# A change to a kernel

A Trainium2 kernel in Tile for eight cores. Each change is traced through the code before it is run; then its result is given, and at the end why.

## The inputs

From the reference program:

~~~python
D_MODEL = 1024
BATCH = 1
SEQ = 1024
DEPTH = 1
GRID_W = 64
CTX_LEN = 256
HEAD_DIM = 64
NA_HEADS = 8
NA_WIDTH = NA_HEADS * HEAD_DIM
NA_WIN_H = 8
NA_WIN_W = 16
HY_WIDTH = D_MODEL // 2
HY_ORDER = 2
HY_SHORT = 3
HY_EMB = 33
HY_BANDS = (HY_EMB - 1) // 2
HY_FFN = 64
HY_FAST_DECAY = 0.3
HY_SLOW_DECAY = 1.5
HY_TARGET = 1e-2
HY_FILTER_SCALE = 0.008
HY_PROJ = (HY_ORDER + 1) * HY_WIDTH
FFN_HIDDEN = -(-(8 * D_MODEL) // (3 * 256)) * 256
N_MOD = 6
ROPE_THETA = 10000.0
RMS_EPS = 1e-6
NEG_INF = -1e30
IN_SPLITS = (NA_WIDTH, 2 * NA_WIDTH, 3 * NA_WIDTH, 3 * NA_WIDTH + HY_WIDTH,
             3 * NA_WIDTH + 2 * HY_WIDTH, 3 * NA_WIDTH + HY_PROJ, 3 * NA_WIDTH + HY_PROJ + D_MODEL)
IN_WIDTH = 3 * NA_WIDTH + HY_PROJ + 2 * D_MODEL
kernel_name = 'hybrid_na_hyena_dit_block'
_drawn_inputs = setup_float32
def setup_float32(seed: int = 0) -> dict:
    key = jax.random.key(0)
    ks = jax.random.split(key, 32)
    f32 = jnp.float32
    def nrm(k, shape, scale):
        return jax.random.normal(k, shape, f32) * scale
    return {
        'x': nrm(ks[0], (BATCH, SEQ, D_MODEL), 1.0),
        'c': nrm(ks[1], (BATCH, D_MODEL), 1.0),
        'ctx': nrm(ks[2], (BATCH, CTX_LEN, D_MODEL), 1.0),
        'c_ctx': nrm(ks[3], (D_MODEL,), 1.0),
        'w_ada': nrm(ks[4], (DEPTH, D_MODEL, N_MOD * D_MODEL), D_MODEL ** -0.5),
        'b_ada': nrm(ks[5], (DEPTH, N_MOD * D_MODEL), 0.02),
        'norm1_g': 1.0 + nrm(ks[6], (DEPTH, D_MODEL), 0.02),
        'norm2_g': 1.0 + nrm(ks[7], (DEPTH, D_MODEL), 0.02),
        'w_in': nrm(ks[8], (DEPTH, D_MODEL, IN_WIDTH), D_MODEL ** -0.5),
        'na_rpb': nrm(ks[9], (DEPTH, NA_HEADS, 2 * NA_WIN_H - 1, 2 * NA_WIN_W - 1), 0.1),
        'hy_conv_w': nrm(ks[10], (DEPTH, HY_SHORT, HY_PROJ), HY_SHORT ** -0.5),
        'hy_conv_b': nrm(ks[11], (DEPTH, HY_PROJ), 0.02),
        'hy_ffn_w1': nrm(ks[12], (DEPTH, HY_EMB, HY_FFN), HY_EMB ** -0.5),
        'hy_ffn_b1': nrm(ks[13], (DEPTH, HY_FFN), 0.1),
        'hy_ffn_w2': nrm(ks[14], (DEPTH, HY_FFN, HY_FFN), HY_FFN ** -0.5),
        'hy_ffn_b2': nrm(ks[15], (DEPTH, HY_FFN), 0.1),
        'hy_sin_freq': 1.0 + nrm(ks[16], (DEPTH, HY_FFN), 0.05),
        'hy_ffn_w3': nrm(ks[17], (DEPTH, HY_FFN, 2 * HY_ORDER * HY_WIDTH), HY_FILTER_SCALE),
        'hy_bias': nrm(ks[18], (DEPTH, HY_ORDER, HY_WIDTH), 0.2),
        'w_na_o': nrm(ks[19], (DEPTH, NA_WIDTH, D_MODEL), NA_WIDTH ** -0.5),
        'w_hy_o': nrm(ks[20], (DEPTH, HY_WIDTH, D_MODEL), HY_WIDTH ** -0.5),
        'w_out': nrm(ks[21], (DEPTH, D_MODEL, D_MODEL), D_MODEL ** -0.5),
        'ffn_w1': nrm(ks[22], (DEPTH, D_MODEL, FFN_HIDDEN), D_MODEL ** -0.5),
        'ffn_w3': nrm(ks[23], (DEPTH, D_MODEL, FFN_HIDDEN), D_MODEL ** -0.5),
        'ffn_w2': nrm(ks[24], (DEPTH, FFN_HIDDEN, D_MODEL), FFN_HIDDEN ** -0.5),
        'final_g': 1.0 + nrm(ks[25], (D_MODEL,), 0.02),
    }
def setup_float32(seed=0):
    import zlib
    import numpy as np
    out = dict(_drawn_inputs(seed))
    spreads = {}
    factors = {'norm1_g': 3.081, 'norm2_g': 6.051, 'na_rpb': 8.0, 'final_g': 2.835}
    for name, (base, spread) in spreads.items():
        noise = np.random.default_rng([zlib.crc32(name.encode()), seed]).standard_normal(out[name].shape)
        drawn = base * np.exp(spread * noise) if base else spread * noise
        out[name] = __import__('jax').numpy.asarray(drawn.astype(out[name].dtype))
    for name, factor in factors.items():
        out[name] = (out[name] * factor).astype(out[name].dtype)
    return out
def setup_inputs():
    return {k: jnp.asarray(v).astype(jnp.bfloat16) for k, v in setup_float32(0).items()}
~~~

## The kernel

This version passes the check below. Parts that the changes do not touch are left out, as marked.

~~~python
import math
import numpy as np
import ml_dtypes
import concourse.bass as bass
from concourse.libnrt import PhysicalAddress, get_dma_mask_from_physical, logical_to_physical_core_id
from concourse import mybir
F32 = mybir.dt.float32
BF = mybir.dt.bfloat16
ACT = mybir.ActivationFunctionType
ALU = mybir.AluOpType
AX = mybir.AxisListType
NEG = -1e30
NRING = 15
NR2 = 4
GROUPS = [list(range(8))]
COLWIN = (0, 8, 24, 32)
def input_shard_spec():
    return {
        "na_rpb": (None, ("core_a", "core_b", "hbm"), None, None),
        "hy_bias": (None, None, ("core_a", "core_b", "hbm")),
        "w_ada": (None, None, ("core_a", "core_b", "hbm")),
        "b_ada": (None, ("core_a", "core_b", "hbm")),
    }
def _bf(a):
    return np.ascontiguousarray(np.asarray(a, np.float32)).astype(ml_dtypes.bfloat16)
def _constants():
    out = {}
    ident = np.eye(128, dtype=np.float32)
# ... lines 29 to 44 left out
    rows, cols = t // 64, t % 64
# ... lines 46 to 49 left out
    cs = np.concatenate([np.cos(ang), np.sin(ang)], 1)
# ... lines 51 to 60 left out
    L = 1024
# ... lines 62 to 78 left out
    wo = np.pi / 2048 * np.outer(2 * s + 1, 2 * f + 1)
    def blk(m):
        return m.reshape(4, 128, 512).transpose(1, 0, 2)
# ... lines 82 to 86 left out
def kernel(tc, ins, outs):
    nc = tc.nc
    out = outs[0]
    C = {k: nc.inline_tensor(v, name="cst_" + k) for k, v in _constants().items()}
    pid = nc.sync.partition_id()
    from contextlib import ExitStack
    W = {k: ins[k] for k in ins}
# ... lines 94 to 96 left out
    s1p = ExitStack()
    per = es.enter_context(tc.sbuf_pool(name="per", bufs=1))
    wt = es.enter_context(tc.sbuf_pool(name="wt", bufs=NRING))
    ps1 = s1p.enter_context(tc.sbuf_pool(name="ps1", bufs=1))
    def wslot(shape, name, dt=BF):
        return wt.tile(shape, dt, name=name, tag="w")
    dr = es.enter_context(tc.tile_pool(name="dr", bufs=1, space=bass.MemoryType.DRAM))
    def P(shape, dt, name, pool=per, **k):
        return pool.tile(shape, dt, name=name, **k)
    s1 = ExitStack()
    sL0 = ExitStack()
    sA = sL0.enter_context(tc.sbuf_pool(name="sE", bufs=1))
    def dup(ap, n):
        return bass.AP(ap.tensor, ap.offset, [[0, n]] + [list(a) for a in ap.ap])
    ET = mybir.EngineType
    ms_ctx = ExitStack()
    ms_ctx.enter_context(tc.manual_schedule(engines={ET.PE, ET.Activation, ET.DVE, ET.Pool}))
    frow = P([3, 128], BF, "frow", ps1)
    for i, nm in enumerate(("hy_sin_freq", "hy_ffn_b1", "hy_ffn_b2")):
        nc.gpsimd.dma_start(out=frow[i:i + 1, :].rearrange("a (g c) -> a g c", g=2), in_=W[nm][0:1, :].unsqueeze(1).to_broadcast([1, 2, 64]))
    crow = P([16, 128], BF, "crow", ps1)
    nc.sync.dma_start(out=crow[0:8, :], in_=W["c"][0].rearrange("(k p) -> k p", p=128))
    nc.sync.dma_start(out=crow[8:16, :], in_=W["c_ctx"].rearrange("(k p) -> k p", p=128))
    zt = P([66, 1024], BF, "zt", sA)
    nc.sync.dma_start(out=zt[:], in_=C["z"][:, :])
    w1b = P([66, 64], BF, "w1b", sA)
    nc.scalar.dma_start(out=w1b[:], in_=dup(W["hy_ffn_w1"][0], 2))
    w2b = P([128, 64], BF, "w2b", sA)
    nc.scalar.dma_start(out=w2b[:], in_=dup(W["hy_ffn_w2"][0], 2))
    sel = P([128, 384], BF, "sel")
    nc.sync.dma_start(out=sel[:], in_=C["sel"][:, :])
    ident = sel[:, 0:128]
    selqI, selqP = sel[:, 128:192], sel[:, 192:256]
    selkI, selkP = sel[:, 256:320], sel[:, 320:384]
    t1d = dr.tile([64, 736], BF, name="t1d")
    nc.gpsimd.dma_start(out=t1d[:], in_=C["neg"][:, :])
    wads = []
    for h in range(2):
        wads.append(wslot([128, 4, 768], "wad"))
        nc.sync.dma_start(out=wads[h][:], in_=w_ada[:, 4 * h:4 * h + 4, :])
    bad = P([12, 128], BF, "bad", ps1)
    nc.scalar.dma_start(out=bad[:], in_=dup(W["b_ada"][0].rearrange("(b p) -> b p", p=128), 2))
    hyb = P([1, 128], BF, "hyb", sA)
    nc.scalar.dma_start(out=hyb[:], in_=W["hy_bias"].rearrange("a b c -> a (b c)"))
    rows = P([16, 128], BF, "rows", ps1)
    cwr = P([9, 128], BF, "cwr", ps1)
    nc.gpsimd.dma_start(out=rows[0:8, :], in_=W["norm1_g"][0].rearrange("(k p) -> k p", p=128))
    nc.gpsimd.dma_start(out=rows[8:16, :], in_=W["norm2_g"][0].rearrange("(k p) -> k p", p=128))
    xt = []
    xd = W["x"][0].rearrange("(t p) d -> p t d", p=128)
    for h in range(4):
        if h % 2 == 0:
            xh = wslot([128, 4, 1024], "xh")
        nc.sync.dma_start(out=xh[:, 2 * (h % 2):2 * (h % 2) + 2], in_=xd[:, 2 * h:2 * h + 2])
        xt += [xh[:, 2 * (h % 2) + i] for i in range(2)]
    w3b = P([128, 4, 64], BF, "w3b", sA)
    w3d = W["hy_ffn_w3"][0].rearrange("h (a c) -> h a c", a=4)
    for g in range(2):
        nc.sync.dma_start(out=w3b[64 * g:64 * g + 64], in_=w3d[:, :, bass.ds(pid * 64, 64)])
    decay = P([128, 8, 64], F32, "decay", sA)
    nc.sync.dma_start(out=decay[:].rearrange("p a c -> p (a c)"), in_=C["decay"][:, :, :][bass.ds(pid, 1)][0])
    cw9 = W["hy_conv_w"][0].rearrange("j (g n) -> (j g) n", g=3)
    for g in range(2):
        nc.sync.dma_start(out=cwr[:, 64 * g:64 * g + 64], in_=cw9[:, bass.ds(pid * 64, 64)])
    rp = W["na_rpb"][:, :, :, :]
    for c_lo, c_hi in ((0, 8), (8, 16), (16, 32), (32, 48), (48, 57), (57, 64)):
# ... lines 163 to 165 left out
        mid = 8 <= c_lo < 57
        src = bass.AP(rp.tensor, rp.offset + st - c_lo + 15, [[31, 15], [0 if mid else -1, n], [1, 16]])
        dst = bass.AP(t1d.tensor, c_lo * 736 + 4 * 32 + st - c0, [[32, 15], [737 if mid else 736, n], [1, 16]])
        nc.gpsimd.dma_start(out=dst, in_=src)
    mh = P([128, 1], F32, "mh")
    nc.vector.memset(mh[:], -0.5)
    psS = s1.enter_context(tc.psum_pool(name="psS", bufs=2))
    psT = s1.enter_context(tc.psum_pool(name="psT", bufs=2))
    psM = s1.enter_context(tc.psum_pool(name="psM", bufs=2))
    alt = [0]
    def M(shape=(128, 512), dt=F32, name="M"):
        return psM.tile(list(shape), dt, name=name, tag="M")
    def T(shape=(128, 512), dt=F32, name="T"):
        return psT.tile(list(shape), dt, name=name, tag="T")
    def E(shape=(128, 512), dt=F32):
        alt[0] ^= 1
        return M(shape, dt) if alt[0] else T(shape, dt)
    warm = psS.tile([128, 1024], F32, name="warm", tag="S")
    def keep_warm(n):
        for i in range(n):
            nc.tensor.matmul(warm[:, 0:384], ident, sel[:], start=True, stop=True)
    idf = P([128, 128], F32, "idf")
    nc.vector.tensor_copy(idf[:], ident)
    keep_warm(4)
    p1 = M()
    for g in range(2):
        nc.tensor.matmul(p1[64 * g:64 * g + 64, :], w1b[:], zt[:, 512 * g:512 * g + 512], start=True, stop=True)
    pt = T([128, 28], BF)
    vec = P([128, 28], F32, "vec")
    nc.tensor.transpose(pt[:, 0:3], frow[:], ident[0:3, 0:3])
    nc.vector.tensor_copy(vec[:, 25:28], pt[:, 0:3])
    frq = P([128, 3], F32, "frq", sA)
    nc.vector.tensor_scalar(frq[:, 0:1], vec[:, 25:26], 1.0 / (2 * math.pi), None, ALU.mult)
    for i in range(2):
        nc.vector.tensor_tensor(out=frq[:, 1 + i:2 + i], in0=frq[:, 0:1], in1=vec[:, 26 + i:27 + i], op=ALU.mult)
    pc0 = T([128, 16], BF)
    nc.tensor.transpose(pc0[:, 0:16], crow[:], ident[0:16, 0:16])
    sil = P([128, 16], F32, "sil")
    nc.scalar.activation(sil[:], pc0[:, 0:16], ACT.Silu)
    MAGIC = 12582912.0
    SC = 6.283185
    def sin_layer(ps, i, name):
        u = P([128, 512], F32, "su", sA)
        nc.vector.tensor_scalar(u[:], ps[:, 0:512], frq[:, 0:1], frq[:, 1 + i:2 + i], ALU.mult, ALU.add)
        r = P([128, 512], F32, "sr", sA)
        nc.vector.tensor_scalar(r[:], u[:], MAGIC, MAGIC, ALU.add, ALU.subtract)
        nc.vector.tensor_tensor(out=u[:], in0=u[:], in1=r[:], op=ALU.subtract)
        h = P([128, 512], BF, name, sA)
        nc.scalar.activation(h[:], u[:], ACT.Sin, scale=SC)
        return h
    hid1 = sin_layer(p1, 0, "hid1")
    silq = P([128, 8, 2, 2], BF, "silq")
# ... lines 218 to 222 left out
    for g in range(2):
        gs = slice(64 * g, 64 * g + 64)
        nc.tensor.matmul(p2[gs, :], w2b[gs, :], hid1[gs, :], start=True, stop=True)
    hid2 = sin_layer(p2, 1, "hid2")
    keep_warm(2)
# ... lines 228 to 233 left out
    mcol = P([128, 2, 6], F32, "mcol")
    nc.vector.tensor_tensor(out=mcol[:].rearrange("p v b -> p b v"), in0=pm[:, :, 0:2], in1=mlo[:], op=ALU.add)
    pmr = T([12, 128])
    nc.tensor.transpose(pmr[:, 0:128], mcol[:].rearrange("p v b -> p (v b)"), idf[:])
    mr = P([12, 128], F32, "mr", ps1)
    nc.vector.tensor_tensor(out=mr[:], in0=pmr[:, 0:128], in1=bad[:], op=ALU.add)
    wqk = wslot([128, 8, 6, 64], "wqk")
    nc.vector.tensor_copy(wqk[0:12, 0, 0, 0:1], mr[:, 0:1])
    wv = w_in[:, :, 0:3072].rearrange("p k (s n) -> p k s n", s=6)
    for sl in range(6):
        nc.sync.dma_start(out=wqk[:, :, sl, :], in_=wv[:, :, sl, bass.ds(pid * 64, 64)])
    rope = wslot([128, 2048], "rope", F32)
    nc.sync.dma_start(out=rope[:], in_=C["rope"][:, :])
# ... lines 247 to 263 left out
    for half in range(2):
        for b in range(4):
            d0 = 4 if half == 0 else 0
            src = bass.AP(t1d.tensor, 16 * b * 736 + d0 * 32, [[32, 8], [736, 16], [1, 384]])
            nc.sync.dma_start(out=Bt[:, half * 4 + b, :], in_=src)
    fi = wslot([128, 2, 4, 512], "fi")
    nc.sync.dma_start(out=fi[:], in_=C["fi"][:, :].rearrange("p (a b n) -> p a b n", a=2, b=4))
    xo = P([128, 1024], BF, "xo")
    nc.sync.dma_start(out=xo[:], in_=W["x"][0][bass.ds(pid * 128, 128), :])
    junkA = P([128, 1024], BF, "junkA", sA)
    junkV = P([128, 1024], BF, "junkV", sA)
    def stat(x_, act):
        ss = sA.tile([128, 1], F32, name="ss", tag="ss", bufs=12)
        if act:
            nc.scalar.activation(junkA[:], x_, ACT.Square, accum_out=ss[:])
        else:
            nc.vector.scalar_tensor_tensor(junkV[:], x_, 1.0, x_, ALU.mult, ALU.mult, accum_out=ss[:])
        ms = sA.tile([128, 1], F32, name="ms", tag="ms", bufs=12)
        nc.gpsimd.tensor_scalar(ms[:], ss[:], 1.0 / 1024, 1e-6, ALU.mult, ALU.add)
        rs = sA.tile([128, 1], F32, name="rs", tag="rs", bufs=12)
        nc.gpsimd.tensor_tensor(out=rs[:], in0=ms[:], in1=mh[:], op=ALU.pow)
        return rs
    hTs = [wslot([128, 8, 512], "hT") for _ in range(2)]
    rss = {}
    def scale(i):
        nc.vector.tensor_scalar(xt[i], xt[i], rss[i][:], None, ALU.mult)
    def trans(i, act):
        pT = E([128, 8, 128], BF)
        for k in range(8):
            nc.tensor.transpose(pT[:, k, :], xt[i][:, 128 * k:128 * k + 128], ident)
        o = hTs[i // 4][:, :, 128 * (i % 4):128 * (i % 4) + 128]
        if act:
            nc.scalar.copy(o, pT[:])
        else:
            nc.vector.tensor_copy(o, pT[:])
    rss[0] = stat(xt[0], True)
    rss[1] = stat(xt[1], True)
    mg = P([12, 8, 128], F32, "mg", ps1)
    with tc.collective(replica_groups=GROUPS, shared_outs=[mg[:]], sems=1) as cc:
        inc = cc.remote_dma_broadcast_einops(mg[:], mr[:], remote_sem=cc.sems[0], repeat="R p f -> S p R f")
        cc.wait_inc(cc.sems[0], inc, acquire=[mg[:]])
    rss[2] = stat(xt[2], True)
    scale(0)
    scale(1)
    keep_warm(2)
    for i in range(8):
        if i < 5:
            rss[i + 3] = stat(xt[i + 3], True)
        if 1 <= i < 7:
            scale(i + 1)
        trans(i, i >= 6)
        if i < 7:
            keep_warm(2)
    pt2 = M([128, 26], BF)
    nc.tensor.transpose(pt2[:, 0:16], rows[:], ident[0:16, 0:16])
    nc.tensor.transpose(pt2[:, 16:25], cwr[:], ident[0:9, 0:9])
    nc.vector.tensor_copy(vec[:, 0:25], pt2[:, 0:25])
    pmc = T([128, 8, 12])
    for r in range(8):
        nc.tensor.transpose(pmc[:, r, :], mg[:, r, :], idf[0:12, 0:12])
    modc = P([128, 2, 48], F32, "modc")
    nc.vector.tensor_copy(modc[:].rearrange("p v (i b) -> p i v b", b=6), pmc[:].rearrange("p i (v b) -> p i v b", v=2))
    g1v = vec[:, 0:8]
    aS = P([128, 2, 8], F32, "aS")
    for v in range(2):
        nc.vector.scalar_tensor_tensor(aS[:, v, :], modc[:, v, 8:16], 1.0, g1v, ALU.add, ALU.mult)
    shb = P([128, 2, 8, 2], BF, "shb")
    nc.vector.tensor_copy(shb[:, :, :, 0], modc[:, :, 0:8])
# ... lines 332 to 334 left out
    for k in range(8):
        if k % 2:
            nc.scalar.activation(wqs[:, k, :], wq0[:, k, :], ACT.Copy, scale=aS[:, 0, k:k + 1])
        else:
            nc.vector.tensor_scalar(wqs[:, k, :], wq0[:, k, :], aS[:, 0, k:k + 1], None, ALU.mult)
    keep_warm(6)
    pbi = T([128, 4, 2])
    for g in range(4):
        for k in range(8):
            wsl = wq0[:, k, 128 * g:128 * g + 128] if g < 3 else wq0[:, k, 64:192]
            nc.tensor.matmul(pbi[:, g, :], wsl, shb[:, g // 3, k, :], start=(k == 0), stop=(k == 7))
    pbc = P([128, 5], F32, "pbc")
    blo = P([128, 4], F32, "blo")
    nc.vector.tensor_copy(blo[:], pbi[:, :, 1])
    nc.vector.tensor_tensor(out=pbc[:, 0:4], in0=pbi[:, :, 0], in1=blo[:], op=ALU.add)
    nc.vector.tensor_scalar(pbc[:, 4:5], pbc[:, 0:1], 0.125, None, ALU.mult)
    a2 = P([128, 8], F32, "a2")
    nc.vector.scalar_tensor_tensor(a2[:], modc[:, 0, 32:40], 1.0, vec[:, 8:16], ALU.add, ALU.mult)
    modd = modc[:, 0, 16:48].rearrange("p (m k) -> p m k", m=4)
    hd = P([128, 8, 4, 64], BF, "hd", sA)
    def taps_of(tl):
        par, b = tl // 4, tl % 4
        hf = b // 2
        lo = 256 * (b % 2)
        lhs = hid2[64 * hf:64 * hf + 64, lo:lo + 256].rearrange("h (p two) -> h p two", two=2)[:, :, par]
        ph = E([128, 256])
        nc.tensor.matmul(ph[:, 0:256], lhs, w3b[64 * hf:64 * hf + 64].rearrange("h a c -> h (a c)"), start=True, stop=True)
        nc.vector.tensor_tensor(
            out=hd[:, tl], in0=ph[:, 0:256].rearrange("p (a c) -> p a c", a=4),
            in1=decay[:, tl, :].unsqueeze(1).to_broadcast([128, 4, 64]), op=ALU.mult)
    wkc = P([128, 8, 128], BF, "wkc", sA)
    hcT = P([128, 8, 256], BF, "hcT", sA)
    kvc = P([128, 256], BF, "kvc", ps1)
    vc = P([128, 2, 64], BF, "vc", ps1)
    hTo = P([128, 8, 128], BF, "hTo")
    xon = P([128, 1024], BF, "xon", sA)
    kc = kvc[0:64, :]
    def ctx_a():
        for t2 in range(2):
            rss[8 + t2] = stat(ctxt[t2], True)
        for k in range(8):
            nc.vector.tensor_scalar(wkc[:, k, :], wq0[:, k, 64:192], aS[:, 1, k:k + 1], None, ALU.mult)
    def ctx_b():
        for t2 in range(2):
            nc.vector.tensor_scalar(ctxt[t2], ctxt[t2], rss[8 + t2][:], None, ALU.mult)
    def ctx_c():
        for t2 in range(2):
            pT = E([128, 8, 128], BF)
            for k in range(8):
                nc.tensor.transpose(pT[:, k, :], ctxt[t2][:, 128 * k:128 * k + 128], ident)
            nc.scalar.copy(hcT[:, :, 128 * t2:128 * t2 + 128], pT[:])
    def ctx_d():
        pkc = E([128, 256])
        for k in range(8):
            nc.tensor.matmul(pkc[:, 0:256], wkc[:, k, :], hcT[:, k, :], start=(k == 0), stop=(k == 7))
        nc.scalar.activation(kvc[:], pkc[:, 0:256], ACT.Identity, bias=pbc[:, 3:4])
    def ctx_e():
        pvc = E([128, 2, 64], BF)
        for t2 in range(2):
            nc.tensor.transpose(pvc[:, t2, :], kvc[64:128, 128 * t2:128 * t2 + 128], ident[64:128, 64:128])
        nc.vector.tensor_copy(vc[:], pvc[:])
    def own_a():
        rss[10] = stat(xo[:], True)
    def own_b():
        nc.vector.tensor_scalar(xon[:], xo[:], rss[10][:], None, ALU.mult)
    def own_c():
        pT = E([128, 8, 128], BF)
        for k in range(8):
            nc.tensor.transpose(pT[:, k, :], xon[:, 128 * k:128 * k + 128], ident)
        nc.scalar.copy(hTo[:], pT[:])
# ... lines 405 to 421 left out
    for n in range(2):
        tk = slice(512 * n, 512 * n + 512)
        pS = [psS.tile([128, 2, 512], F32, name="S", tag="S") for _ in range(2)]
# ... lines 425 to 463 left out
    yR = P([128, 8, 128], BF, "yR")
    nc.vector.tensor_copy(yR[:, 0, 0:1], qkc[:, 1023:1024])
    KK = P([128, 2, 2, 2, 4, 64], BF, "KK", ps1)
    for j in range(4):
        pk = E([128, 4, 128])
        for kind, src in enumerate((hs, hm, hs, hm)):
# ... lines 470 to 472 left out
        od = sA.tile([128, 2, 128], F32, name="kod", tag="kod", bufs=2)
# ... lines 474 to 484 left out
    wo = []
# ... lines 486 to 490 left out
    wout = []
# ... lines 492 to 495 left out
    sL0.close()
    sA = s1.enter_context(tc.sbuf_pool(name="sL", bufs=1, reuse_waits="tile"))
    wq = wq0
    zH = P([128, 8, 64], BF, "zH", ps1)
    zX = P([128, 8, 128], BF, "zX", ps1)
    def taps(u_, b, par, j):
        s_ = 256 * b + par + j
        return u_[:, s_:s_ + 256].rearrange("c (p two) -> c p two", two=2)[:, :, 0]
# ... lines 504 to 516 left out
        for dst, sI, sP in ((q_aug, selqI, selqP), (k_aug, selkI, selkP)):
# ... lines 518 to 533 left out
    def long_conv(zin, o, name):
        U = P([128, 2, 2, 4, 64], BF, "U", sA)
# ... lines 536 to 548 left out
        PC = P([128, 2, 2, 256], BF, "PC", sA)
        PS = P([128, 2, 2, 256], BF, "PS", sA)
# ... lines 551 to 553 left out
        Y = P([128, 2, 2, 256], BF, "Y", sA)
        nc.vector.tensor_tensor(out=Y[:, :, 0, :], in0=PC[:, :, 0, :], in1=PS[:, :, 1, :], op=ALU.subtract)
        nc.vector.tensor_tensor(out=Y[:, :, 1, :], in0=PS[:, :, 0, :], in1=PC[:, :, 1, :], op=ALU.add)
        Z = P([128, 2, 2, 4, 64], BF, "Z", sA)
# ... lines 558 to 560 left out
        py = M([128, 8, 64])
# ... lines 562 to 570 left out
    py = long_conv(lambda tl: zH[:, tl, :], 0, "0")
    z1 = P([128, 8, 64], BF, "z1", sA)
    nc.vector.tensor_tensor(out=z1[:], in0=py[:], in1=zX[:, :, 0:64], op=ALU.mult)
    py = long_conv(lambda tl: z1[:, tl, :], 1, "1")
# ... lines 575 to 584 left out
    with tc.collective(replica_groups=GROUPS, shared_outs=[yR[:]], sems=1) as cc:
        inc = cc.remote_dma_broadcast_einops(yR[64:128], yv[:, 1], remote_sem=cc.sems[0], rearrange="R P S F -> S P R F")
        cc.wait_inc(cc.sems[0], inc, acquire=[yR[64:128]])
    def attn_tile(tile_):
        half, cb = tile_ // 4, tile_ % 4
        def qv(t_, n):
            return t_[0:n, 128 * tile_:128 * tile_ + 128]
        S = psS.tile([128, 1024], F32, name="S", tag="S")
        kv = k_aug[:, :].rearrange("d (r c) -> d r c", c=64)[:, 4 * half:4 * half + 12, COLWIN[cb]:COLWIN[cb] + 32]
        nc.tensor.matmul(S[:, 0:384], qv(q_aug, 80), kv, start=True, stop=False)
        nc.tensor.matmul(S[:, 0:384], ident, Bt[:, tile_, :], start=False, stop=True)
        nc.tensor.matmul(S[:, 384:512], qv(qraw, 64), kc[:, 0:128], start=True, stop=True)
        nc.tensor.matmul(S[:, 512:640], qv(qraw, 64), kc[:, 128:256], start=True, stop=True)
        nm = sA.tile([128, 1], F32, name="nm", tag="nm", bufs=3)
        nc.vector.tensor_reduce(out=nm[:], in_=S[:, 0:640], axis=AX.X, op=ALU.max, negate=True)
        Pt = sA.tile([128, 640], BF, name="Pt", tag="Pt", bufs=2)
        sm = sA.tile([128, 1], F32, name="sm", tag="sm", bufs=3)
        nc.scalar.activation(Pt[:], S[:, 0:640], ACT.Exp, bias=nm[:], accum_out=sm[:])
        ri = sA.tile([128, 1], F32, name="ri", tag="ri", bufs=3)
        nc.vector.reciprocal(ri[:], sm[:])
        nc.vector.tensor_scalar(Pt[:], Pt[:], ri[:], None, ALU.mult)
        pT = T([128, 5, 128], BF)
        for i in range(5):
            nc.tensor.transpose(pT[:, i, :], Pt[:, 128 * i:128 * i + 128], ident)
        PT = sA.tile([128, 5, 128], BF, name="PT", tag="PT", bufs=2)
        if tile_ % 2:
            nc.vector.tensor_copy(PT[:], pT[:])
        else:
            nc.scalar.copy(PT[:], pT[:])
        po = T([64, 128])
        for i in range(5):
            lhs = Vw[:, cb * 4 + half + i, :] if i < 3 else vc[:, i - 3, :]
            nc.tensor.matmul(po[:, 0:128], lhs, PT[:, i, :], start=(i == 0), stop=(i == 4))
        dst = yT[:, 0, :].rearrange("d (r c) -> d r c", c=64)[:, 8 * half:8 * half + 8, 16 * cb:16 * cb + 16]
        nc.scalar.copy(dst, po[:, 0:128].rearrange("d (r c) -> d r c", c=16)[:, ::-1])
    for tile_ in range(8):
        attn_tile(tile_)
    yv = yT[:].rearrange("d a (s t) -> d a s t", s=8)
    with tc.collective(replica_groups=GROUPS, shared_outs=[yR[:]], sems=1) as cc:
        inc = cc.remote_dma_broadcast_einops(yR[0:64], yv[:, 0], remote_sem=cc.sems[0], rearrange="R P S F -> S P R F")
        cc.wait_inc(cc.sems[0], inc, acquire=[yR[0:64]])
    xoT = P([128, 8, 128], BF, "xoT")
    px = M([128, 8, 128], BF)
    for k in range(8):
        nc.tensor.transpose(px[:, k, :], xo[:, 128 * k:128 * k + 128], ident)
    nc.vector.tensor_copy(xoT[:], px[:])
    sg = P([128, 16, 128], BF, "sg")
    for g in range(4):
        pg = M([128, 4, 128])
        for c in range(4):
            for k in range(8):
                nc.tensor.matmul(pg[:, c, :], gw[g][:, k, 128 * c:128 * c + 128], hTo[:, k, :], start=(k == 0), stop=(k == 7))
        th = sA.tile([128, 4, 128], BF, name="th", tag="th", bufs=2)
        nc.scalar.activation(th[:], pg[:], ACT.Tanh, scale=0.5)
        nc.vector.tensor_scalar(sg[:, 4 * g:4 * g + 4, :], th[:], 0.5, 0.5, ALU.mult, ALU.add)
    s1.close()
    s1p.close()
    s2 = ExitStack()
    sB = s2.enter_context(tc.sbuf_pool(name="sB", bufs=1, reuse_waits="tile"))
    psB = s2.enter_context(tc.psum_pool(name="psB", bufs=8))
    def B(shape=(128, 512), dt=F32, name="B"):
        return psB.tile(list(shape), dt, name=name, tag="B")
    w1c, w3c, w2c = [], [], []
    wt2 = s2.enter_context(tc.sbuf_pool(name="wt2", bufs=NR2, reuse_waits="tile"))
    nsl = [0]
    def ffn_slot(shape, name):
        nsl[0] += 1
        if 6 < nsl[0] <= 6 + NR2:
            return wt2.tile(shape, BF, name=name, tag="w2")
        return wslot(shape, name)
    w1d = W["ffn_w1"][0].rearrange("(k p) n -> p k n", p=128)
    w3d_ = W["ffn_w3"][0].rearrange("(k p) n -> p k n", p=128)
    for g in range(6):
        n = 512 if g < 5 else 256
        for lst, d in ((w1c, w1d), (w3c, w3d_)):
            t_ = ffn_slot([128, 8, n], "wf")
            nc.sync.dma_start(out=t_[:], in_=d[:, :, 512 * g:512 * g + n])
            lst.append(t_)
    w2d = W["ffn_w2"][0].rearrange("(k p) n -> p k n", p=128)
    for g in range(6):
        n = 4 if g < 5 else 2
        t_ = ffn_slot([128, n, 1024], "w2")
        nc.sync.dma_start(out=t_[:], in_=w2d[:, 4 * g:4 * g + n, :])
        w2c.append(t_)
    fg = P([128, 1024], BF, "fg", sB)
    nc.gpsimd.dma_start(out=fg[:], in_=W["final_g"][:].unsqueeze(0).partition_broadcast(128))
    mT = P([128, 8, 128], BF, "mT", sB)
    for g in range(2):
        pa = B([128, 4, 128])
        pb = B([128, 4, 128])
        for c in range(4):
            for i in range(8):
                nc.tensor.matmul(pa[:, c, :], wo[g][0:64, i, 128 * c:128 * c + 128], yR[0:64, i, :], start=(i == 0), stop=(i == 7))
            for i in range(8):
                nc.tensor.matmul(pb[:, c, :], wo[g][64:128, i, 128 * c:128 * c + 128], yR[64:128, i, :], start=(i == 0), stop=(i == 7))
        ma = sB.tile([128, 4, 128], BF, name="ma", tag="ma", bufs=2)
        mb = sB.tile([128, 4, 128], BF, name="mb", tag="mb", bufs=2)
        nc.vector.tensor_tensor(out=ma[:], in0=pa[:], in1=sg[:, 4 * g:4 * g + 4, :], op=ALU.mult)
        nc.vector.tensor_tensor(out=mb[:], in0=pb[:], in1=sg[:, 8 + 4 * g:12 + 4 * g, :], op=ALU.mult)
        nc.vector.tensor_tensor(out=mT[:, 4 * g:4 * g + 4, :], in0=ma[:], in1=mb[:], op=ALU.add)
    x1T = P([128, 8, 128], F32, "x1T", sB)
    sq = P([128, 8, 128], BF, "sq", sB)
    oneb = P([128, 1], BF, "oneb", sB)
    nc.vector.memset(oneb[:], 1.0)
    ones = P([128, 128], F32, "ones", sB)
    nc.vector.memset(ones[:], 1.0)
    for c in range(8):
        po = B([128, 128])
        for k in range(8):
            nc.tensor.matmul(po[:, 0:128], wout[c // 4][:, k, 128 * (c % 4):128 * (c % 4) + 128], mT[:, k, :], start=(k == 0), stop=(k == 7))
        nc.vector.scalar_tensor_tensor(x1T[:, c, :], po[:, 0:128], modd[:, 0, c:c + 1], xoT[:, c, :], ALU.mult, ALU.add)
        nc.scalar.activation(sq[:, c, :], x1T[:, c, :], ACT.Square)
    pst = B([128, 1])
    for c in range(8):
        nc.tensor.matmul(pst[:, 0:1], sq[:, c, :], oneb[:], start=(c == 0), stop=(c == 7))
    def rstd_of(ps, name):
        ms = P([128, 1], F32, name + "m", sB)
        nc.vector.tensor_scalar(ms[:], ps[:, 0:1], 1.0 / 1024, 1e-6, ALU.mult, ALU.add)
        rs = P([128, 1], F32, name + "r", sB)
        nc.gpsimd.tensor_tensor(out=rs[:], in0=ms[:], in1=mh[:], op=ALU.pow)
        return rs
    rs2 = rstd_of(pst, "n2")
    dg = P([128, 128], F32, "dg", sB)
    nc.vector.tensor_scalar(dg[:], idf[:], rs2[:], None, ALU.mult)
    prb = B([128, 128])
    nc.tensor.matmul(prb[:, 0:128], ones[:], dg[:], start=True, stop=True)
    x1n = P([128, 8, 128], F32, "x1n", sB)
    h2T = P([128, 8, 128], BF, "h2T", sB)
    for hh in range(2):
        sl = slice(4 * hh, 4 * hh + 4)
        nc.vector.tensor_tensor(out=x1n[:, sl, :], in0=x1T[:, sl, :], in1=prb[:, 0:128].unsqueeze(1).to_broadcast([128, 4, 128]), op=ALU.mult)
        for c in range(4 * hh, 4 * hh + 4):
            if c % 2:
                nc.scalar.activation(h2T[:, c, :], x1n[:, c, :], ACT.Identity, bias=modd[:, 1, c:c + 1], scale=a2[:, c:c + 1])
            else:
                nc.vector.tensor_scalar(h2T[:, c, :], x1n[:, c, :], a2[:, c:c + 1], modd[:, 1, c:c + 1], ALU.mult, ALU.add)
    hidT = P([128, 22, 128], BF, "hidT", sB)
    for g in range(6):
        nb = 4 if g < 5 else 2
        pu = B([128, nb, 128])
        pw = B([128, nb, 128])
        for ps, wl in ((pu, w1c), (pw, w3c)):
            for c in range(nb):
                for k in range(8):
                    nc.tensor.matmul(ps[:, c, :], wl[g][:, k, 128 * c:128 * c + 128], h2T[:, k, :], start=(k == 0), stop=(k == 7))
        sl_ = sB.tile([128, 4, 128], BF, name="sl", tag="sl", bufs=2)
        nc.scalar.activation(sl_[:, 0:nb, :], pu[:], ACT.Silu)
        nc.vector.tensor_tensor(out=hidT[:, 4 * g:4 * g + nb, :], in0=pw[:], in1=sl_[:, 0:nb, :], op=ALU.mult)
    x2T = P([128, 8, 128], F32, "x1n", sB)
    sq2 = P([128, 8, 128], BF, "sq", sB)
    pst2 = B([128, 1])
    ptk = [B([128, 4, 128]), B([128, 4, 128])]
    for c in range(8):
        po = B([128, 128])
        for h in range(22):
            nc.tensor.matmul(po[:, 0:128], w2c[h // 4][:, h % 4, 128 * c:128 * c + 128], hidT[:, h, :], start=(h == 0), stop=(h == 21))
        nc.vector.scalar_tensor_tensor(x2T[:, c, :], po[:, 0:128], modd[:, 3, c:c + 1], x1T[:, c, :], ALU.mult, ALU.add)
        nc.scalar.activation(sq2[:, c, :], x2T[:, c, :], ACT.Square)
        nc.tensor.transpose(ptk[c // 4][:, c % 4, :], x2T[:, c, :], idf[:])
    for c in range(8):
        nc.tensor.matmul(pst2[:, 0:1], sq2[:, c, :], oneb[:], start=(c == 0), stop=(c == 7))
    rs3 = rstd_of(pst2, "n3")
    y = P([128, 1024], BF, "y", sB)
    for hh in range(2):
        nc.vector.scalar_tensor_tensor(y[:, 512 * hh:512 * hh + 512], ptk[hh][:].rearrange("p a b -> p (a b)"), rs3[:], fg[:, 512 * hh:512 * hh + 512], ALU.mult, ALU.mult)
    ev = [wslot([128, 4, 1024], "ev") for _ in range(2)]
    for e_ in ev:
        nc.vector.memset(e_[:], 0.0)
    with tc.collective(replica_groups=GROUPS, shared_outs=[ev[0][:], ev[1][:]], sems=1) as cc:
        for arm in tc.SwitchCoreId([mybir.EngineType.Pool], n=256):
            me = arm.logical % 8
            dst = PhysicalAddress.from_phys(logical_to_physical_core_id(arm.logical - me, arm.node_id_4), node_id=arm.node_id_4)
            assert dst.rid == arm.pa.rid
            if me:
                cc.remote_dma(ev[me // 4][:, me % 4, :], y[:], remote_sem=cc.sems[0], pid=dst.pnc, routing_id=dst.rid,
                              dma_engine_mask=get_dma_mask_from_physical(arm.pa.phys, dst.phys))
            else:
                cc.wait_entry_barrier(synchronizes=[])
                tot = 0
                for r in range(1, 8):
                    src = logical_to_physical_core_id(arm.logical + r, arm.node_id_4)
                    tot += get_dma_mask_from_physical(src, arm.pa.phys).bit_count()
                cc.wait_inc(cc.sems[0], tot, acquire=[ev[0][:], ev[1][:]])
    od_ = out[0].rearrange("(r p) d -> p r d", p=128)
    nc.scalar.dma_start(out=od_[:, 0, :], in_=y[:])
    nc.sync.dma_start(out=od_[:, 1:4], in_=ev[0][:, 1:4])
    nc.sync.dma_start(out=od_[:, 4:8], in_=ev[1][:])
    s2.close()
    es.close()
~~~

## The check

Each version is built for the chip and then run in the instruction-level simulator with its race detector on. The run must end, and the outputs must be finite and agree with the reference within bounds. A version can fail by a data race, a semaphore race, a deadlock, NaN or inf, wrong values, a read of memory that it has not written, or a refusal by the build. The simulator fills memory that was never written with NaN and refuses most reads of bytes that still belong to an earlier tile. Tile gives a tile its slot at its first write; tiles of one tag take their slots in the order in which the code first writes them, while other ready work may be reordered; a deadlock over slots is found when the kernel is built.

## Change 1, to the kernel above

~~~diff
--- before.py
+++ after.py
@@ -138,10 +138,11 @@
     nc.scalar.dma_start(out=bad[:], in_=dup(W["b_ada"][0].rearrange("(b p) -> b p", p=128), 2))
     hyb = P([1, 128], BF, "hyb", sA)
     nc.scalar.dma_start(out=hyb[:], in_=W["hy_bias"].rearrange("a b c -> a (b c)"))
-    rows = P([16, 128], BF, "rows", ps1)
+    rows = P([24, 128], BF, "rows", ps1)
     cwr = P([9, 128], BF, "cwr", ps1)
     nc.gpsimd.dma_start(out=rows[0:8, :], in_=W["norm1_g"][0].rearrange("(k p) -> k p", p=128))
     nc.gpsimd.dma_start(out=rows[8:16, :], in_=W["norm2_g"][0].rearrange("(k p) -> k p", p=128))
+    nc.gpsimd.dma_start(out=rows[16:24, :], in_=W["final_g"].rearrange("(k p) -> k p", p=128))
     xt = []
     xd = W["x"][0].rearrange("(t p) d -> p t d", p=128)
     for h in range(4):
@@ -191,7 +192,7 @@
     for g in range(2):
         nc.tensor.matmul(p1[64 * g:64 * g + 64, :], w1b[:], zt[:, 512 * g:512 * g + 512], start=True, stop=True)
     pt = T([128, 28], BF)
-    vec = P([128, 28], F32, "vec")
+    vec = P([128, 36], F32, "vec")
     nc.tensor.transpose(pt[:, 0:3], frow[:], ident[0:3, 0:3])
     nc.vector.tensor_copy(vec[:, 25:28], pt[:, 0:3])
     frq = P([128, 3], F32, "frq", sA)
@@ -314,10 +315,13 @@
         trans(i, i >= 6)
         if i < 7:
             keep_warm(2)
-    pt2 = M([128, 26], BF)
-    nc.tensor.transpose(pt2[:, 0:16], rows[:], ident[0:16, 0:16])
-    nc.tensor.transpose(pt2[:, 16:25], cwr[:], ident[0:9, 0:9])
-    nc.vector.tensor_copy(vec[:, 0:25], pt2[:, 0:25])
+    pt2 = M([128, 34], BF)
+    nc.tensor.transpose(pt2[:, 0:24], rows[:], ident[0:24, 0:24])
+    nc.tensor.transpose(pt2[:, 24:33], cwr[:], ident[0:9, 0:9])
+    nc.vector.tensor_copy(vec[:, 0:16], pt2[:, 0:16])
+    nc.vector.tensor_copy(vec[:, 28:36], pt2[:, 16:24])
+    nc.vector.tensor_copy(vec[:, 16:25], pt2[:, 24:33])
+    fgc = vec[:, 28:36]
     pmc = T([128, 8, 12])
     for r in range(8):
         nc.tensor.transpose(pmc[:, r, :], mg[:, r, :], idf[0:12, 0:12])
@@ -641,9 +645,11 @@
     s1p.close()
     s2 = ExitStack()
     sB = s2.enter_context(tc.sbuf_pool(name="sB", bufs=1, reuse_waits="tile"))
-    psB = s2.enter_context(tc.psum_pool(name="psB", bufs=8))
+    psB = s2.enter_context(tc.psum_pool(name="psB", bufs=4))
     def B(shape=(128, 512), dt=F32, name="B"):
         return psB.tile(list(shape), dt, name=name, tag="B")
+    def K(shape=(128, 512), dt=F32, name="K"):
+        return psB.tile(list(shape), dt, name=name, tag="K")
     w1c, w3c, w2c = [], [], []
     wt2 = s2.enter_context(tc.sbuf_pool(name="wt2", bufs=NR2, reuse_waits="tile"))
     nsl = [0]
@@ -666,108 +672,118 @@
         t_ = ffn_slot([128, n, 1024], "w2")
         nc.sync.dma_start(out=t_[:], in_=w2d[:, 4 * g:4 * g + n, :])
         w2c.append(t_)
-    fg = P([128, 1024], BF, "fg", sB)
-    nc.gpsimd.dma_start(out=fg[:], in_=W["final_g"][:].unsqueeze(0).partition_broadcast(128))
+    HV = (slice(0, 64), slice(64, 128))
+    def bc(ap, n=64):
+        return ap.unsqueeze(2).to_broadcast([128, ap.shape[1], n])
+    onem = P([128, 128], BF, "onem", sB)
+    nc.vector.memset(onem[:], 1.0 / 1024)
+    epst = P([128, 1], F32, "epst", sB)
+    nc.vector.memset(epst[:], 1e-6)
+    g2f = P([128, 8], F32, "g2f", sB)
+    nc.gpsimd.tensor_tensor(out=g2f[:], in0=modd[:, 3, :], in1=fgc, op=ALU.mult)
     mT = P([128, 8, 128], BF, "mT", sB)
-    for g in range(2):
-        pa = B([128, 4, 128])
-        pb = B([128, 4, 128])
-        for c in range(4):
-            for i in range(8):
-                nc.tensor.matmul(pa[:, c, :], wo[g][0:64, i, 128 * c:128 * c + 128], yR[0:64, i, :], start=(i == 0), stop=(i == 7))
-            for i in range(8):
-                nc.tensor.matmul(pb[:, c, :], wo[g][64:128, i, 128 * c:128 * c + 128], yR[64:128, i, :], start=(i == 0), stop=(i == 7))
-        ma = sB.tile([128, 4, 128], BF, name="ma", tag="ma", bufs=2)
-        mb = sB.tile([128, 4, 128], BF, name="mb", tag="mb", bufs=2)
-        nc.vector.tensor_tensor(out=ma[:], in0=pa[:], in1=sg[:, 4 * g:4 * g + 4, :], op=ALU.mult)
-        nc.vector.tensor_tensor(out=mb[:], in0=pb[:], in1=sg[:, 8 + 4 * g:12 + 4 * g, :], op=ALU.mult)
-        nc.vector.tensor_tensor(out=mT[:, 4 * g:4 * g + 4, :], in0=ma[:], in1=mb[:], op=ALU.add)
-    x1T = P([128, 8, 128], F32, "x1T", sB)
-    sq = P([128, 8, 128], BF, "sq", sB)
-    oneb = P([128, 1], BF, "oneb", sB)
-    nc.vector.memset(oneb[:], 1.0)
-    ones = P([128, 128], F32, "ones", sB)
-    nc.vector.memset(ones[:], 1.0)
-    for c in range(8):
-        po = B([128, 128])
-        for k in range(8):
-            nc.tensor.matmul(po[:, 0:128], wout[c // 4][:, k, 128 * (c % 4):128 * (c % 4) + 128], mT[:, k, :], start=(k == 0), stop=(k == 7))
-        nc.vector.scalar_tensor_tensor(x1T[:, c, :], po[:, 0:128], modd[:, 0, c:c + 1], xoT[:, c, :], ALU.mult, ALU.add)
-        nc.scalar.activation(sq[:, c, :], x1T[:, c, :], ACT.Square)
-    pst = B([128, 1])
-    for c in range(8):
-        nc.tensor.matmul(pst[:, 0:1], sq[:, c, :], oneb[:], start=(c == 0), stop=(c == 7))
-    def rstd_of(ps, name):
-        ms = P([128, 1], F32, name + "m", sB)
-        nc.vector.tensor_scalar(ms[:], ps[:, 0:1], 1.0 / 1024, 1e-6, ALU.mult, ALU.add)
-        rs = P([128, 1], F32, name + "r", sB)
-        nc.gpsimd.tensor_tensor(out=rs[:], in0=ms[:], in1=mh[:], op=ALU.pow)
-        return rs
-    rs2 = rstd_of(pst, "n2")
-    dg = P([128, 128], F32, "dg", sB)
-    nc.vector.tensor_scalar(dg[:], idf[:], rs2[:], None, ALU.mult)
-    prb = B([128, 128])
-    nc.tensor.matmul(prb[:, 0:128], ones[:], dg[:], start=True, stop=True)
-    x1n = P([128, 8, 128], F32, "x1n", sB)
+    for hv in HV:
+        for g in range(2):
+            pa = K([128, 4, 64])
+            pb = K([128, 4, 64])
+            for c in range(4):
+                for i in range(8):
+                    nc.tensor.matmul(pa[:, c, :], wo[g][0:64, i, 128 * c:128 * c + 128], yR[0:64, i, hv], start=(i == 0), stop=(i == 7))
+                for i in range(8):
+                    nc.tensor.matmul(pb[:, c, :], wo[g][64:128, i, 128 * c:128 * c + 128], yR[64:128, i, hv], start=(i == 0), stop=(i == 7))
+            ma = sB.tile([128, 4, 64], BF, name="ma", tag="ma", bufs=2)
+            mb = sB.tile([128, 4, 64], BF, name="mb", tag="mb", bufs=2)
+            nc.vector.tensor_tensor(out=ma[:], in0=pa[:], in1=sg[:, 4 * g:4 * g + 4, hv], op=ALU.mult)
+            nc.vector.tensor_tensor(out=mb[:], in0=pb[:], in1=sg[:, 8 + 4 * g:12 + 4 * g, hv], op=ALU.mult)
+            nc.vector.tensor_tensor(out=mT[:, 4 * g:4 * g + 4, hv], in0=ma[:], in1=mb[:], op=ALU.add)
+    x1T = P([128, 2, 8, 64], F32, "x1T", sB)
+    x1f = P([128, 2, 8, 64], F32, "x1f", sB)
+    sq = P([128, 2, 8, 64], BF, "sq", sB)
+    x1a = P([128, 2, 8, 64], F32, "x1a", sB)
     h2T = P([128, 8, 128], BF, "h2T", sB)
-    for hh in range(2):
-        sl = slice(4 * hh, 4 * hh + 4)
-        nc.vector.tensor_tensor(out=x1n[:, sl, :], in0=x1T[:, sl, :], in1=prb[:, 0:128].unsqueeze(1).to_broadcast([128, 4, 128]), op=ALU.mult)
-        for c in range(4 * hh, 4 * hh + 4):
-            if c % 2:
-                nc.scalar.activation(h2T[:, c, :], x1n[:, c, :], ACT.Identity, bias=modd[:, 1, c:c + 1], scale=a2[:, c:c + 1])
-            else:
-                nc.vector.tensor_scalar(h2T[:, c, :], x1n[:, c, :], a2[:, c:c + 1], modd[:, 1, c:c + 1], ALU.mult, ALU.add)
+    rb = P([128, 2, 64], F32, "rb", sB)
+    for h, hv in enumerate(HV):
+        po = B([128, 8, 64])
+        pss = B([128, 64])
+        for c in range(8):
+            for k in range(8):
+                nc.tensor.matmul(po[:, c, :], wout[c // 4][:, k, 128 * (c % 4):128 * (c % 4) + 128], mT[:, k, hv], start=(k == 0), stop=(k == 7))
+            nc.vector.scalar_tensor_tensor(x1T[:, h, c, :], po[:, c, :], modd[:, 0, c:c + 1], xoT[:, c, hv], ALU.mult, ALU.add)
+            nc.scalar.activation(sq[:, h, c, :], x1T[:, h, c, :], ACT.Square)
+        for c in range(8):
+            nc.tensor.matmul(pss[:, 0:64], onem[:], sq[:, h, c, :], start=(c == 0), stop=(c == 7))
+        nc.vector.tensor_tensor(out=x1a[:, h], in0=x1T[:, h], in1=bc(a2[:]), op=ALU.mult)
+        rd = sB.tile([128, 64], F32, name="rd", tag="rd", bufs=2)
+        nc.scalar.activation(rd[:], pss[:, 0:64], ACT.Sqrt, bias=epst[:])
+        nc.vector.reciprocal(rb[:, h, :], rd[:])
+        for cs in (slice(0, 4), slice(4, 8)):
+            xn = sB.tile([128, 4, 64], F32, name="xn", tag="xn", bufs=2)
+            nc.vector.tensor_tensor(out=xn[:], in0=x1a[:, h, cs], in1=rb[:, h, :].unsqueeze(1).to_broadcast([128, 4, 64]), op=ALU.mult)
+            nc.vector.tensor_tensor(out=h2T[:, cs, hv], in0=xn[:], in1=bc(modd[:, 1, cs]), op=ALU.add)
+        nc.gpsimd.tensor_tensor(out=x1f[:, h], in0=x1T[:, h], in1=bc(fgc), op=ALU.mult)
     hidT = P([128, 22, 128], BF, "hidT", sB)
     for g in range(6):
         nb = 4 if g < 5 else 2
-        pu = B([128, nb, 128])
-        pw = B([128, nb, 128])
-        for ps, wl in ((pu, w1c), (pw, w3c)):
-            for c in range(nb):
-                for k in range(8):
-                    nc.tensor.matmul(ps[:, c, :], wl[g][:, k, 128 * c:128 * c + 128], h2T[:, k, :], start=(k == 0), stop=(k == 7))
+        pu = K([128, nb, 128])
+        pw = K([128, nb, 128])
+        for hv in (HV if g == 0 else (slice(0, 128),)):
+            for ps, wl in ((pu, w1c), (pw, w3c)):
+                for c in range(nb):
+                    for k in range(8):
+                        nc.tensor.matmul(ps[:, c, hv], wl[g][:, k, 128 * c:128 * c + 128], h2T[:, k, hv], start=(k == 0), stop=(k == 7))
         sl_ = sB.tile([128, 4, 128], BF, name="sl", tag="sl", bufs=2)
         nc.scalar.activation(sl_[:, 0:nb, :], pu[:], ACT.Silu)
         nc.vector.tensor_tensor(out=hidT[:, 4 * g:4 * g + nb, :], in0=pw[:], in1=sl_[:, 0:nb, :], op=ALU.mult)
-    x2T = P([128, 8, 128], F32, "x1n", sB)
-    sq2 = P([128, 8, 128], BF, "sq", sB)
-    pst2 = B([128, 1])
-    ptk = [B([128, 4, 128]), B([128, 4, 128])]
-    for c in range(8):
-        po = B([128, 128])
-        for h in range(22):
-            nc.tensor.matmul(po[:, 0:128], w2c[h // 4][:, h % 4, 128 * c:128 * c + 128], hidT[:, h, :], start=(h == 0), stop=(h == 21))
-        nc.vector.scalar_tensor_tensor(x2T[:, c, :], po[:, 0:128], modd[:, 3, c:c + 1], x1T[:, c, :], ALU.mult, ALU.add)
-        nc.scalar.activation(sq2[:, c, :], x2T[:, c, :], ACT.Square)
-        nc.tensor.transpose(ptk[c // 4][:, c % 4, :], x2T[:, c, :], idf[:])
-    for c in range(8):
-        nc.tensor.matmul(pst2[:, 0:1], sq2[:, c, :], oneb[:], start=(c == 0), stop=(c == 7))
-    rs3 = rstd_of(pst2, "n3")
-    y = P([128, 1024], BF, "y", sB)
-    for hh in range(2):
-        nc.vector.scalar_tensor_tensor(y[:, 512 * hh:512 * hh + 512], ptk[hh][:].rearrange("p a b -> p (a b)"), rs3[:], fg[:, 512 * hh:512 * hh + 512], ALU.mult, ALU.mult)
     ev = [wslot([128, 4, 1024], "ev") for _ in range(2)]
     for e_ in ev:
         nc.vector.memset(e_[:], 0.0)
-    with tc.collective(replica_groups=GROUPS, shared_outs=[ev[0][:], ev[1][:]], sems=1) as cc:
-        for arm in tc.SwitchCoreId([mybir.EngineType.Pool], n=256):
-            me = arm.logical % 8
-            dst = PhysicalAddress.from_phys(logical_to_physical_core_id(arm.logical - me, arm.node_id_4), node_id=arm.node_id_4)
-            assert dst.rid == arm.pa.rid
-            if me:
-                cc.remote_dma(ev[me // 4][:, me % 4, :], y[:], remote_sem=cc.sems[0], pid=dst.pnc, routing_id=dst.rid,
-                              dma_engine_mask=get_dma_mask_from_physical(arm.pa.phys, dst.phys))
-            else:
-                cc.wait_entry_barrier(synchronizes=[])
-                tot = 0
-                for r in range(1, 8):
-                    src = logical_to_physical_core_id(arm.logical + r, arm.node_id_4)
-                    tot += get_dma_mask_from_physical(src, arm.pa.phys).bit_count()
-                cc.wait_inc(cc.sems[0], tot, acquire=[ev[0][:], ev[1][:]])
-    od_ = out[0].rearrange("(r p) d -> p r d", p=128)
-    nc.scalar.dma_start(out=od_[:, 0, :], in_=y[:])
-    nc.sync.dma_start(out=od_[:, 1:4], in_=ev[0][:, 1:4])
-    nc.sync.dma_start(out=od_[:, 4:8], in_=ev[1][:])
+    od_ = out[0].rearrange("(r h p) d -> h p r d", h=2, p=64)
+    for h, hv in enumerate(HV):
+        pst = B([64, 1])
+        ptk = [K([64, 4, 128]), K([64, 4, 128])]
+        sq2 = sB.tile([128, 8, 64], BF, name="sq2", tag="sq2", bufs=2)
+        xfs = []
+        def tr(c):
+            nc.tensor.transpose(ptk[c // 4][:, c % 4, :], xfs[c][:], idf[:])
+            nc.tensor.matmul(pst[:, 0:1], sq2[:, c, :], onem[:, 0:1], start=(c == 0), stop=(c == 7))
+        for c in range(8):
+            po = B([128, 64])
+            for j in range(22):
+                nc.tensor.matmul(po[:, 0:64], w2c[j // 4][:, j % 4, 128 * c:128 * c + 128], hidT[:, j, hv], start=(j == 0), stop=(j == 21))
+            x2 = sB.tile([128, 64], F32, name="x2", tag="x2", bufs=3)
+            xf = sB.tile([128, 64], F32, name="xf", tag="xf", bufs=3)
+            xfs.append(xf)
+            nc.vector.scalar_tensor_tensor(x2[:], po[:, 0:64], modd[:, 3, c:c + 1], x1T[:, h, c, :], ALU.mult, ALU.add)
+            nc.vector.scalar_tensor_tensor(xf[:], po[:, 0:64], g2f[:, c:c + 1], x1f[:, h, c, :], ALU.mult, ALU.add)
+            nc.scalar.activation(sq2[:, c, :], x2[:], ACT.Square)
+            if c:
+                tr(c - 1)
+        tr(7)
+        rs3 = sB.tile([64, 1], F32, name="rs3", tag="rs3", bufs=2)
+        rd3 = sB.tile([64, 1], F32, name="rd3", tag="rd3", bufs=2)
+        nc.scalar.activation(rd3[:], pst[:, 0:1], ACT.Sqrt, bias=epst[0:64])
+        nc.vector.reciprocal(rs3[:], rd3[:])
+        y = P([64, 1024], BF, "y%d" % h, sB)
+        nc.scalar.activation(y[:, 0:512], ptk[0][:].rearrange("p a b -> p (a b)"), ACT.Copy, scale=rs3[:])
+        nc.vector.tensor_scalar(y[:, 512:1024], ptk[1][:].rearrange("p a b -> p (a b)"), rs3[:], None, ALU.mult)
+        evs = [ev[0][hv], ev[1][hv]]
+        with tc.collective(replica_groups=GROUPS, shared_outs=evs, sems=1) as cc:
+            for arm in tc.SwitchCoreId([mybir.EngineType.Pool], n=256):
+                me = arm.logical % 8
+                dst = PhysicalAddress.from_phys(logical_to_physical_core_id(arm.logical - me, arm.node_id_4), node_id=arm.node_id_4)
+                assert dst.rid == arm.pa.rid
+                if me:
+                    cc.remote_dma(ev[me // 4][hv, me % 4, :], y[:], remote_sem=cc.sems[0], pid=dst.pnc, routing_id=dst.rid,
+                                  dma_engine_mask=get_dma_mask_from_physical(arm.pa.phys, dst.phys))
+                else:
+                    cc.wait_entry_barrier(synchronizes=[])
+                    tot = 0
+                    for r in range(1, 8):
+                        src = logical_to_physical_core_id(arm.logical + r, arm.node_id_4)
+                        tot += get_dma_mask_from_physical(src, arm.pa.phys).bit_count()
+                    cc.wait_inc(cc.sems[0], tot, acquire=evs)
+        nc.scalar.dma_start(out=od_[h, :, 0, :], in_=y[:])
+        nc.sync.dma_start(out=od_[h, :, 1:4], in_=ev[0][hv, 1:4])
+        nc.sync.dma_start(out=od_[h, :, 4:8], in_=ev[1][hv])
     s2.close()
     es.close()
~~~

### Trace

1. Hunks in order.
- `rows` grows from 16 to 24 partitions and gets a third Pool DMA from `final_g`.
- `vec` grows from 28 to 36 columns.
- `pt2` grows from 26 to 34 bf16 columns. One copy becomes three, and `fgc = vec[:, 28:36]`.
- `psB` has `bufs=4` and two tags, `B` and `K`.
- `fg`, `oneb`, `ones`, `dg`, `x1n` and `rstd_of` go. `onem`, `epst`, `g2f`, `x1f`, `x1a`, `rb`, `rd` and `xn` arrive.
- The mixing, norm and first FFN group run on token halves `hv`.
- The two `ev` memsets move ahead of the output loop.
- The last projection, `y`, the collective and the output DMAs run once per half.

2. `rows` and `vec`. Does each column keep its meaning? `rows[16:24]` is written by DMA before the transpose reads `rows[:]`, and the [24,128] input takes `ident[0:24, 0:24]`. Columns 0..15 are the norms, 16..23 `final_g`, 24..32 the conv rows. The copies put these at `vec` 0:16, 28:36 and 16:25. The frequency columns 25:28 are untouched. Norm and conv columns stay where earlier readers expect them.

3. `pt2` in PSUM. The Trainium skill states that a 2-byte transpose writes pairs and that an odd count zeroes the half-word after the last element. Columns 24..32 start at byte 48, 4-byte aligned, and number nine. The zero lands in column 33, inside the tile and unread. The first transpose has 24 columns, an even count. Closed.

4. PSUM banks. Four `B` plus four `K` slots make 8 banks of 2 KiB. Among the largest tiles are `po` [128,8,64] F32 = 2048 bytes and `ptk` [64,4,128] F32 = 2048 bytes; none is larger. Each fits one bank.

5. Is a bank shared by PE and DVE at once? In the norm loop `po[:, c, :]` is read by DVE while PE would write chunk c+1 of the same bank. Both name one tile, and Tile's bank tracker serialises a same-bank pair of two engines. `start` at chunk c+1 clears bits, not data, and chunk c's group is already complete. In FFN group 0, `ps[:, c, hv]` runs each 8-step group to its stop before the next starts. No open group loses its bits.

6. The long group `pst`: steps start at `tr(0)` and stop at `tr(7)`, with `po` and `ptk` matmuls between. Those are other tiles, so other banks. Output partitions 0..63 are the same each time.

7. Slots of `B` in the last loop. First writes go po0, po1, `pst` (in `tr(0)`), po2, po3. At po2 four slots suffice. po3 needs po0's slot, freed by the two DVE `scalar_tensor_tensor` of c=0, which depend on nothing later. At c=7, po7 waits likewise on po4. For h=1 the second `pst` can take a released slot after ACT's Sqrt. `K` needs two `ptk` per half beside the released `pu` and `pw`. No cycle.

8. Slots of `x2` and `xf`, three each. `xf` at c=3 needs xf0's transpose, `tr(0)`, issued by PE after po1. PE reaches it without c=3. At c=7 the need is `tr(4)`, issued after po5. `sq2` has two buffers, one per half. Closed.

9. Do the earlier `ev` memsets deadlock DVE? FFN tiles number 12 + 6 = 18, of which `nsl` 7..10 sit in `wt2`, leaving 14 in ring `w` of 15. The two `ev` follow. Every `hidT` multiply is written before them, and its producers are the last reads of `w1c` and `w3c`; eight of those tiles are in ring `w`. Their release needs no later DVE work. The last `w2c` loads wait on `wo`, `wout` or `w1c`, all read earlier on PE. So the memsets get slots without reads of `w2c`.

10. Arithmetic. `onem` is 1/1024, exact in bf16, so `pss` is the mean square on all 128 rows and `rb` is 1/sqrt(mean + 1e-6). `x1a = x1T*a2`, `xn = x1a*rb`, then `modd[:, 1]` is added, the old affine regrouped. For the output, `xf = po*g2f + x1T*fgc` with `g2f = modd3*fgc`, so `xf` equals x2 times the final gain. `sq2` squares the unscaled `x2`. The transpose gives [64,128] per chunk and `rs3` is per token. The result equals the old formula, and the F32 `x1f` loses nothing that matters.

11. Operand legality. Pool operations read only SBUF (`modd`, `fgc`, `x1T`). Bias `epst[0:64]` and scale `rs3` are [64,1], matching their 64-partition inputs. DVE pairs start at partition 0, and each two-input DVE instruction has at most one PSUM tensor: `po` with `xoT`, `x1T` or `x1f`; `pa` or `pb` with `sg`; `pw` with `sl_`. Matmuls at `yR[64:128]` pair with `wo[g][64:128]`, and write their own tile `pb`, so row tiles do not share a bank. The fp32 transpose has fp32 `idf` and an fp32 output.

12. The collectives. Each half has its own `sems=1`, entry barrier and `tot`. Sender `me` writes `ev[me // 4][hv, me % 4, :]` from a 64-partition `y`, matching shape. The memsets precede both, and `shared_outs=evs` names the written half. Output DMAs of half 0 read partitions 0..63 while half 1's remote writes land on 64..127, so bytes are disjoint. `y0` and `y1` are separate tiles, so no sender overwrites data in flight. Pool on core 0 waits for half 0 before its second arm. A sender of half 0 needs nothing from core 0's half 1. The increment count comes from engine masks, as before; how a 64-partition remote copy spreads over its mask the Trainium skill does not say directly for `remote_dma`.

13. Output addressing. `od_[h, p, r]` is row r*128 + 64h + p. Core r's token p of half h is exactly that. Slice `[64, 3, 1024]` matches `ev[0][hv, 1:4]`.

14. Space at the tail, bytes per partition. `wt` 15*8192 = 122880, `wt2` 4*8192 = 32768.
New `sB`: onem 256, mT 2048, ma and mb 2048, x1T, x1f and x1a 12288, sq 2048, h2T 2048, rb 512, rd 512, xn 2048, hidT 5632, sl 2048, sq2 2048, x2 and xf 1536, two `y` 4096, small tiles about 192: together 39360.
Printed `per`: sel 768, idf 512, vec 160, xo, hTo, yR and xoT 8192, sg 4096, modc 384, the rest about 450: 14560.
Sum 209568 against about 208 KiB, so about 3,300 remain. The old `sB` was about 31.5 KB. Whether left-out lines put more tiles in `per` (where `Bt` lives, for one) cannot be read here, so this closes only on the printed lines.

15. Removed waits. `rstd_of` carried DVE to Pool and back; its replacement is ACT Sqrt then DVE `reciprocal`, with Tile making the semaphores. The slot of `x1n` is no longer reused by a second `x1n` tile, and `sq` is no longer reused. Each new name has a writer before its first read: `x1f[:, h]` by Pool in the norm loop, `g2f` before it, `epst` by memset.

16. Weighing. The riskiest new access is the second half's remote write into `ev`, closed by the memsets before the loop, the disjoint partitions and its own semaphore. The remaining doubt is SBUF space, about 8 KB larger with some allocations unseen, and then the partial `shared_outs`. No printed line shows a failure, so a pass is forecast, with a build refusal over space as the likeliest alternative.

Verdict before the run: it passes the check (chance of passing: 77 in 100).

### Result

The version failed with a semaphore race.

~~~text
concourse.bass_interp.WorkerRaceCondition: Worker process crashed during simulation: 2 (exit code 1)
Worker 2 raised bass_rust.SemaphoreRace: Pool (I-2930) waits for semaphore $255 monotonic_255 >= 64, which can be met by core 1 (I-2921) (incremented it to 50), core 6 (I-2921) (incremented it to 52), core 3 (I-2921) (incremented it to 54), core 2 (I-2921) (incremented it to 56), core 5 (I-2921) (incremented it to 58), core 7 (I-2921) (incremented it to 60), core 0 (I-2921) (incremented it to 62), core 4 (I-2921) (incremented it to 64) and also by core 6 (I-2921) (incremented it to 52), core 3 (I-2921) (incremented it to 54), core 2 (I-2921) (incremented it to 56), core 5 (I-2921) (incremented [cut]
~~~

## Trying a fix

Worker 2 reports its Pool wait I-2930 for `monotonic_255 >= 64`. Eight I-2921 increments, core 1's to 50 through core 4's to 64, meet it. A second list starts with core 6's to 52, so core 1's is missing there; the rest is cut. Each core adds 2, so 16 per collective and 64 for the fourth, half 0's: likely its entry barrier. The change's `with tc.collective` inside `for h, hv` adds a fifth. Its ready signals name only `ev`, cleared by the early memsets, and half 0's data goes only to core 0, so the fifth signal of a peer other than core 0 is ordered after neither this wait nor core 1's fourth increment. The `yR` collectives are ordered by all-to-all receipt of `yR[:]`. One barrier must serve both halves: one collective with a data semaphore per half does so without another exchange.

~~~diff
--- before.py
+++ after.py
@@ -739,4 +739,5 @@
         nc.vector.memset(e_[:], 0.0)
     od_ = out[0].rearrange("(r h p) d -> h p r d", h=2, p=64)
+    ys = []
     for h, hv in enumerate(HV):
         pst = B([64, 1])
@@ -765,23 +766,26 @@
         nc.vector.reciprocal(rs3[:], rd3[:])
         y = P([64, 1024], BF, "y%d" % h, sB)
+        ys.append(y)
         nc.scalar.activation(y[:, 0:512], ptk[0][:].rearrange("p a b -> p (a b)"), ACT.Copy, scale=rs3[:])
         nc.vector.tensor_scalar(y[:, 512:1024], ptk[1][:].rearrange("p a b -> p (a b)"), rs3[:], None, ALU.mult)
-        evs = [ev[0][hv], ev[1][hv]]
-        with tc.collective(replica_groups=GROUPS, shared_outs=evs, sems=1) as cc:
-            for arm in tc.SwitchCoreId([mybir.EngineType.Pool], n=256):
-                me = arm.logical % 8
-                dst = PhysicalAddress.from_phys(logical_to_physical_core_id(arm.logical - me, arm.node_id_4), node_id=arm.node_id_4)
-                assert dst.rid == arm.pa.rid
-                if me:
-                    cc.remote_dma(ev[me // 4][hv, me % 4, :], y[:], remote_sem=cc.sems[0], pid=dst.pnc, routing_id=dst.rid,
+    with tc.collective(replica_groups=GROUPS, shared_outs=[ev[0][:], ev[1][:]], sems=2) as cc:
+        for arm in tc.SwitchCoreId([mybir.EngineType.Pool], n=256):
+            me = arm.logical % 8
+            dst = PhysicalAddress.from_phys(logical_to_physical_core_id(arm.logical - me, arm.node_id_4), node_id=arm.node_id_4)
+            assert dst.rid == arm.pa.rid
+            if me:
+                for h, hv in enumerate(HV):
+                    cc.remote_dma(ev[me // 4][hv, me % 4, :], ys[h][:], remote_sem=cc.sems[h], pid=dst.pnc, routing_id=dst.rid,
                                   dma_engine_mask=get_dma_mask_from_physical(arm.pa.phys, dst.phys))
-                else:
-                    cc.wait_entry_barrier(synchronizes=[])
-                    tot = 0
-                    for r in range(1, 8):
-                        src = logical_to_physical_core_id(arm.logical + r, arm.node_id_4)
-                        tot += get_dma_mask_from_physical(src, arm.pa.phys).bit_count()
-                    cc.wait_inc(cc.sems[0], tot, acquire=evs)
-        nc.scalar.dma_start(out=od_[h, :, 0, :], in_=y[:])
+            else:
+                cc.wait_entry_barrier(synchronizes=[])
+                tot = 0
+                for r in range(1, 8):
+                    src = logical_to_physical_core_id(arm.logical + r, arm.node_id_4)
+                    tot += get_dma_mask_from_physical(src, arm.pa.phys).bit_count()
+                for h, hv in enumerate(HV):
+                    cc.wait_inc(cc.sems[h], tot, acquire=[ev[0][hv], ev[1][hv]])
+    for h, hv in enumerate(HV):
+        nc.scalar.dma_start(out=od_[h, :, 0, :], in_=ys[h][:])
         nc.sync.dma_start(out=od_[h, :, 1:4], in_=ev[0][hv, 1:4])
         nc.sync.dma_start(out=od_[h, :, 4:8], in_=ev[1][hv])
~~~

Only four collectives remain, so no fifth ready signal can fill the count of 64. Half 0 still has its own send, count and output DMAs. Each of `cc.sems[0]` and `cc.sems[1]` gains exactly `tot`, one send per peer. No tile is added and SBUF stays the same. The new risks are two semaphore slots in one collective, two sends in one arm, and a fault in values or memory that the race hid; these weigh less than the closed order. Chance of passing: 80 in 100.

The patched version passed the check.

The pass confirms that one collective with two data semaphores removes the race and that two sends in one arm are accepted; the patched version was not run on a chip. The patch cures the fault. Half 0's send and output DMAs are now written after half 1's compute, giving up their place between the halves. "One barrier must serve both halves" is too strong: an exchange delivering to every core between two collectives could also order them.

## Why change 1 failed

The rule that decides the case is the one for a wait for at least a count: another core's increment that it did not count is safe only when ordered after the wait, or after the increments that it counted. Of the fourth round, a core's own wait covers only the signals that landed at that core, so it orders neither that round's signals nor that round's wait at a third core.

Before the change the gather to core 0 was the last collective, so no later round could reach its count.

On a chip nothing printed shows damage: `ev` is cleared before either half, so only the checker objects; not run.

The trace in hindsight. Step 12 went wrong: "Each half has its own `sems=1`, entry barrier and `tot`." It separated the data semaphores and assumed the entry barriers were equally separate, though they count on one monotonic semaphore. It never asked what keeps a fast core's second entry signal behind a slow core's first. The fixed `dst` of the arms was the line to ask it of.

In step 16 "its own semaphore" holds for the data alone and leaves the entry count unexamined, so "No printed line shows a failure" is false. The space sums of step 14 recount correctly, and the patched version adds no tile.

To carry over. When two collectives follow each other and their entry rounds share one monotonic count, as here, check what orders each core's next entry signal after every other core's earlier entry wait, or after the increments that the wait counted. A gather to a single core does not give that order to the other cores. Separate data semaphores in `cc.sems` do not separate those rounds.
